# A change to a kernel

A Trainium2 kernel in raw Bass. Each change is traced through the code before it is run; then its result is given, and at the end why.

## The inputs

From the reference program:

~~~python
D_MODEL = 1024
BATCH = 1
SEQ = 1024
DEPTH = 1
CHUNK = 64
Q_BLOCK = 128
NORM_EPS = 1e-6
GDN_HEADS = 4
GDN_HEAD_DIM = 128
GDN_WIDTH = GDN_HEADS * GDN_HEAD_DIM
CONV_WIDTH = 4
MLA_HEADS = 8
MLA_NOPE_DIM = 64
MLA_ROPE_DIM = 32
MLA_V_DIM = 64
MLA_Q_RANK = 256
MLA_KV_RANK = 128
MLA_WIDTH = MLA_HEADS * MLA_V_DIM
ROPE_THETA = 10000.0
MIX_WIDTH = GDN_WIDTH + MLA_WIDTH
D_FF = 4 * D_MODEL
IN_SIZES = (GDN_WIDTH, GDN_WIDTH, GDN_WIDTH, GDN_WIDTH, GDN_HEADS, GDN_HEADS,
            MLA_Q_RANK, MLA_KV_RANK, MLA_ROPE_DIM)
IN_WIDTH = 4 * GDN_WIDTH + 2 * GDN_HEADS + MLA_Q_RANK + MLA_KV_RANK + MLA_ROPE_DIM
CONV_WIDTH_2 = 512
CONV_GROUPS = 8
CONV_TAPS = 3
N_HEADS = 8
HEAD_DIM = 64
ATTN_WIDTH = N_HEADS * HEAD_DIM
D_FF_2 = 4 * D_MODEL
N_MOD = 6
EPS = 1e-6
IN_COLS = 3 * CONV_WIDTH_2 + 3 * ATTN_WIDTH + 2 * D_MODEL
_drawn_inputs = setup_inputs
def setup_inputs(seed=0):
    out = dict(first_inputs(seed))
    for name, value in second_inputs(seed + 1).items():
        if name != "x":
            out[name + "_2"] = value
    return out
def setup_inputs(seed=0):
    import zlib
    import numpy as np
    out = dict(_drawn_inputs(seed))
    spreads = {}
    factors = {'q_norm': 3.555,
     'b_ada_2': 5.437,
     'g_post_mix_2': 4.236,
     'g_pre_mlp_2': 4.196,
     'g_post_mlp_2': 4.137}
    for name, (base, spread) in spreads.items():
        noise = np.random.default_rng([zlib.crc32(name.encode()), seed]).standard_normal(out[name].shape)
        drawn = base * np.exp(spread * noise) if base else spread * noise
        out[name] = __import__('jax').numpy.asarray(drawn.astype(out[name].dtype))
    for name, factor in factors.items():
        out[name] = (out[name] * factor).astype(out[name].dtype)
    return out
~~~

## The kernel

This version passes the check below. Parts that the changes do not touch are left out, as marked.

~~~python
import math
from contextlib import ExitStack
import concourse.bass as bass
import numpy as np
from concourse import mybir
F32 = mybir.dt.float32
F32R = mybir.dt.float32r
I32 = mybir.dt.int32
ALU = mybir.AluOpType
ACT = mybir.ActivationFunctionType
AX_X = mybir.AxisListType.X
P = 128
# ... lines 13 to 20 left out
CHUNK = 64
# ... lines 22 to 42 left out
SB_DIM = 64
# ... lines 44 to 83 left out
SUM_AT = {x: n + 1 for n, x in enumerate(SUM_ORDER)}
ADA_SHARE = [3, 4] * 6 + [3, 3]
DOWN_ORDER = (1, 2, 5, 6, 3, 7, 4)
DOWN_GROUP = {1: 0, 2: 0, 6: 0, 5: 1, 3: 1, 7: 1, 4: 1}
DOWN_TOTAL = 7 * FFN_CHUNKS
LATER = {
    "up_prod": ("mla_scores", 64), "down_done": ("mla_turned", 96), "early_prod": ("mla_pv", 32), "up_hi_done": ("mla_exp_done", 66),
    "down_hi": ("mla_pt_done", 96), "up_copied": ("conv_tanh_done", 12), "early_copied": ("decay_done", 8), "t_hi_done": ("o_inter_done", 16),
    "up_squared": ("o_ss_done", 9), "early_squared": ("lat_done", 8), "up_lo_done": ("s_dec_done", 15), "up_sum_done": ("level_done", 40),
    "down_t_lo": ("o_rstd_done", 8), "down_t_sum": ("p_decay_done", 8), "up_out": ("v_new_done", 16), "up_hid": ("gdn_turn_read", 24),
    "early_out": ("a_t_done", 8), "early_hid": ("tr0_done", 8), "t_lo_done": ("t_last_done", 8), "t_sum_done": ("mla_max_done", 65),
    "down_s_lo": ("gdn_out_done", 8), "down_s_sum": ("o_taken", 9), "down_taken": ("conv_silu_done", 12), "ada_scaled": ("tail_prod", 7),
    "mid_stored": ("consts_in", 16), "hid_early_stored": ("pos_in", 16), "up_raw_in0": ("vec_in", 160), "up_raw_in1": ("mla_w_in", 640),
# ... lines 97 to 103 stand in the diff
}
FROM = {name: count for name, (first, count) in LATER.items()}
def ada_tiles(s):
    first = sum(ADA_SHARE[:s])
    return range(first, first + (ADA_SHARE[s] if s < len(ADA_SHARE) else 0))
def ada_part_tiles(u, p):
    if u >= 2 and p in (1, 5):
        return ada_tiles(u - 2)[:2] if p == 1 else ada_tiles(u - 2)[2:]
    return ()
def ada_step_tile(u, p):
    n = {1: 0, 5: 1, 2: 2, 7: 3}.get(p)
    return ada_tiles(u - 1)[n:n + 1] if 1 <= u <= len(ADA_SHARE) and n is not None else ()
def down_before(i):
# ... lines 117 to 152 left out
def in_sum(u, p):
# ... lines 154 to 181 left out
def sb_piece(u, f):
    return 3 * (u // 2) + u % 2 + f
def sb_read(i, u, h, f):
    return 2 * SB_PIECES * i + 6 * (u // 2) + 2 * (u % 2) + (1 + u % 2) * h + f + 1
def sb_column(i, t):
    u = SB_ORDERS[i].index(t)
    return sorted(SB_ORDERS[i][u // 4 * 4:u // 4 * 4 + 4]).index(t) * P
def sb_runs(i, half):
    tiles = sorted(SB_ORDERS[i][4 * half:4 * half + 4])
    cuts = [n for n in range(4) if n == 0 or tiles[n] != tiles[n - 1] + 1] + [4]
    return [(tiles[a] * P, a * P, (b - a) * P) for a, b in zip(cuts, cuts[1:])]
def sb_group_tile(g):
    i, rest = divmod(g, SB_GROUPS)
# ... lines 195 to 201 stand in the diff
    return slice(g * CHUNK, (g + 1) * CHUNK)
MLA_PAIRS = MLA_HEADS // 2
MLA_CHUNKS = 6
MLA_STEPS = (0, 1, 3, 4, 5, 7)
MLA_BANKS = (1, 3, 1, 3, 7, 7)
MLA_FIRST_BANKS = (7, 0, 1, 2, 3, 6)
MLA_FIRST_FEATS = (2, 4, 4, 4, 5, 6)
LAT_GROUPS = ((0, 0), (1, 0), (0, 1), (1, 1), (2, 0), (2, 1), (3, 0), (3, 1))
LAT_BANKS = (7, 0, 1, 2, 3, 6, 4, 5)
V_BANKS = (4, 5, 7, 0, 1, 2, 3, 6)
def mla_chunk_count(i, n):
    return MLA_CHUNKS * i + n + 1 if i < 2 else (MLA_CHUNKS + 2) * i - 3 + n + 1 + (1 if n >= 2 else 0)
def mla_sum_count(i, half):
# ... lines 215 to 227 left out
LEVELS = (1, 2, 4, 8, 16, 32)
C_LEVEL = 640
C_ID64 = C_LEVEL + CHUNK * len(LEVELS)
C_CSUM64 = C_ID64 + CHUNK
C_KEYCAP = C_CSUM64 + CHUNK
# ... lines 233 to 236 left out
N_CONST = C_QUARTER_ANGLE + 1
# ... lines 238 to 244 left out
def constants():
    c = np.zeros((P, N_CONST), np.float32)
    r, k = np.arange(P)[:, None], np.arange(P)[None, :]
    same = r // CHUNK == k // CHUNK
# ... lines 249 to 253 left out
    for n, s in enumerate(LEVELS):
        c[:, C_LEVEL + n * CHUNK:C_LEVEL + (n + 1) * CHUNK] = ((k[:, :CHUNK] // s) % 2 == 1) & (r % CHUNK // s == k[:, :CHUNK] // s - 1)
    c[:, C_KEYCAP:C_KEYCAP + P] = np.where(k < r, 0.0, SB_MASKED)
    c[:, C_ID64:C_ID64 + CHUNK] = r % CHUNK == k[:, :CHUNK]
    c[:, C_CSUM64:C_CSUM64 + CHUNK] = r % CHUNK <= k[:, :CHUNK]
# ... lines 259 to 266 left out
class Ring:
    SLOTS = 4
    def __init__(self, sem, total, raws, his, los, after=None):
# ... lines 270 to 294 left out
    def split(self, pool, n0, trips, j, width=1024):
# ... lines 296 to 302 left out
        pool.tensor_tensor(self.lo[s][:, 0:width], self.raw[r][:, 0:width], self.hi[s][:, 0:width].bitcast(F32),
                           ALU.subtract).then_inc(self.split_done, 1)
    def split_high(self, act, j):
        r, s = j % self.nraw, j % self.nslab
        act.wait_ge(self.raw_full[r], self.fills[r] * 16 + 16 * (j // self.nraw) + 16)
        act.copy(self.hi[s][:], self.raw[r][:]).then_inc(self.hi_done, 1)
    def split_low(self, dve, j):
        r, s = j % self.nraw, j % self.nslab
        dve.wait_ge(self.hi_done, self.base + j + 1)
        dve.tensor_tensor(self.lo[s][:], self.raw[r][:], self.hi[s][:].bitcast(F32), ALU.subtract).then_inc(self.split_done, 1)
# ... lines 313 to 329 left out
def two_blocks(nc, d, out):
    ctx = ExitStack()
    with ctx:
        sems = {}
        def sem(name):
            first = LATER[name][0] if name in LATER else name
            if first not in sems:
                sems[first] = ctx.enter_context(nc.semaphore(first))
            return sems[first]
# ... lines 339 to 342 left out
        consts = sb("consts", 0, [P, N_CONST])
# ... lines 344 to 351 left out
        ident = consts[:, C_ID:C_ID + P]
        ones = consts[:, C_ONES:C_ONES + P]
# ... lines 354 to 419 left out
        def blocks(name, kb):
            return [sb(f"{name}{a}", kb + a, [P, GDN_BLOCKS, CHUNK]) for a in range(2)]
        k_w, v_b, u_s, w_t, k_d, o_i = (tile_pair(n, kb) for n, kb in (
            ("k_w", 25), ("v_b", 29), ("u", 41), ("w_T", 45), ("k_dec", 49), ("o_inter", 53)))
        e_d, a_t, m_s, t_f = ([blocks(f"{n}{x}_", kb + 2 * x) for x in range(2)]
                              for n, kb in (("decay", 89), ("a_T", 93), ("a_level", 97), ("t_inv", 101)))
        t_r = [blocks(f"t_inv_T{x}_", 105 + 2 * x) for x in range(3)]
        y_s, p_t = blocks("level_y", 111), blocks("p_T", 113)
        def t_home(i):
            return (0, 2, 1)[i % 3]
        def t_slot(i, n):
            return (t_home(i), t_home(i - 1) if i else 1)[n % 2]
# ... lines 432 to 485 left out
        ps = ctx.enter_context(nc.psum_tensor("ps", [P, 8, HALF], F32))
# ... lines 487 to 533 left out
        def by_block(rows, q):
            return rows.rearrange("p (h q c) -> p h q c", h=2, q=2)[:, :, q, :]
# ... lines 536 to 541 left out
        def t_operand(p, w, h, ops, rows):
# ... lines 543 to 547 left out
            return rows[:, r:r + 4, c:c + 256]
# ... lines 549 to 604 left out
        def _(sp):
# ... lines 606 to 612 left out
            sp.dma_start(consts[:], d["consts"]).then_inc(sem("consts_in"), 16)
# ... lines 614 to 818 left out
        def _(pool):
# ... lines 820 to 849 left out
            pool.wait_ge(sem("lat_sq_done"), 2 * NT)
# ... lines 851 to 863 left out
            def each_block(mask):
                return consts[:, mask:mask + CHUNK].unsqueeze(1).broadcast_to([P, GDN_BLOCKS, CHUNK])
            def gdn_levels(i, n):
                for a in range(2):
# ... lines 868 to 870 left out
                    pool.tensor_tensor(m_s[(n + i) % 2][a][:], a_t[i % 2][a][:], each_block(C_LEVEL + n * CHUNK), ALU.mult)\
# ... lines 872 to 940 left out
        def _(pe):
# ... lines 942 to 1000 left out
            pe.transpose(ps[:, 4, 0:N_VEC], vec_rows[0:N_VEC, :], consts[0:N_VEC, C_ID:C_ID + N_VEC])
            pe.transpose(ps[:, 4, 256:256 + N_VEC2], vec2_rows[0:N_VEC2, :], consts[0:N_VEC2, C_ID:C_ID + N_VEC2])\
# ... lines 1003 to 1032 left out
            def decay_sum(n, lhs, rows):
                return pe.matmul(ps[:, 7, n * n_gh:(n + 1) * n_gh], consts[rows, lhs:lhs + P], la[rows, :], start=True, stop=True)
            decay_sum(0, C_ONES, slice(0, CHUNK))
# ... lines 1036 to 1040 left out
            decay_sum(3, C_ONES, slice(CHUNK, P)).then_inc(sem("cumsum_prod"), 1)
# ... lines 1042 to 1072 left out
            def mla_scores(i, s):
                t, h = s // 2, s % 2
                n = (t + 1) * P
                if s == 0:
                    pe.wait_ge(sem("proj_read"), 8 * i + 9)
                    pe.wait_ge(sem("mla_rope_done"), 2 * i + 2)
                    if i < 2:
                        pe.wait_ge(sem("mla_k_rope_done"), 2 * i + 2)
                elif s in (8, 9) and i < MLA_PAIRS - 1:
                    pe.wait_ge(sem("mla_rope_done"), 2 * i + s - 5)
# ... lines 1083 to 1136 left out
            for n in range(MLA_CHUNKS):
                pe.wait_ge(sem("lat_feat_done"), MLA_FIRST_FEATS[n])
# ... lines 1139 to 1141 left out
            for t, b in enumerate(V_BANKS):
                name, count = (("mla_k_rope_done", 1), ("mla_k_rope_done", 1), ("proj_read", 3), ("proj_read", 5),
                               ("mla_rope_done", 1), ("mla_rope_done", 2), ("proj_read", 7), ("proj_read", 9))[t]
# ... lines 1145 to 1160 left out
            def chunk_cols(i, a, c):
                return slice((2 * i + a) * P + c * CHUNK, (2 * i + a) * P + (c + 1) * CHUNK)
            def block_products(bank, lhs, rhs, width, signal):
                for h, c, g in gdn_blocks():
                    n = 2 * h + c
                    mm = pe.matmul(ps[gdn_half(g), bank, n * width:(n + 1) * width], lhs(2 * g + h, c, gdn_half(g), n),
                                   rhs(2 * g + h, c, gdn_half(g), n), start=True, stop=True)
                mm.then_inc(sem(signal), 1)
            def gdn_prepare(i, a):
                b, t = GDN_FIRST_BANKS[a] if i == 0 else 4, 2 * i + a
                if i == 0 and a == 0:
                    pe.wait_ge(sem("g_scales_done"), 2)
                elif i and a == 0:
                    pe.wait_ge(sem("gdn_turn_read"), 6 * i - 6)
                elif i:
                    pe.wait_ge(sem("a_t_done"), 2 * i + 1)
                for h in range(2):
                    for g in range(2):
                        la = g_la[:, t, 2 * g + h:2 * g + h + 1].broadcast_to([P, CHUNK])
                        pe.matmul(ps[gdn_half(g), b, (2 + h) * P:(3 + h) * P], la, consts[:, C_CSUM:C_CSUM + P],
# ... lines 1181 to 1192 stand in the diff
                pe.wait_ge(sem("wu_done"), 4 * i + 2 * a + 2)
                for h in range(2):
                    for g in range(2):
                        mm = pe.matmul(ps[gdn_half(g), 5, h * P:(h + 1) * P], w_t[a][:, 2 * g + h, c * CHUNK:(c + 1) * CHUNK],
                                       state[c][:, 2 * g + h, :], start=True, stop=True)
                mm.then_inc(sem("ws_prod"), 1)
                for h in range(2):
                    for g in range(2):
                        mm = pe.matmul(ps[gdn_half(g), 6, (2 + h) * P:(3 + h) * P], qkv[:, 2 * g + h, chunk_cols(i, a, c)],
                                       state[c][:, 2 * g + h, :], start=True, stop=True)
                mm.then_inc(sem("qs_prod"), 1)
            def gdn_state_update(i, k, last=False):
                a, c = k // 2, k % 2
# ... lines 1206 to 1222 left out
            def gdn_turns(i, a):
# ... lines 1224 to 1230 left out
                block_products(5, lambda h, c, rows, n: qkv[:, 2 * GDN_HEADS + h, chunk_cols(i, a, c)],
                               lambda h, c, rows, n: ident, P, "gdn_turned")
                if a:
                    pe.wait_ge(sem("gdn_turn_read"), 6 * i + 2)
                block_products(6, lambda h, c, rows, n: qkv[:, GDN_HEADS + h, chunk_cols(i, a, c)],
                               lambda h, c, rows, n: qkv[:, h, chunk_cols(i, a, c)], CHUNK, "gdn_turned")
# ... lines 1237 to 1240 left out
                block_products(4, lambda h, c, rows, n: qkv[:, GDN_HEADS + h, chunk_cols(i, a, c)],
                               lambda h, c, rows, n: ident, P, "gdn_turned")
            def gdn_pair(i):
                more = i < GDN_PAIRS - 1
                if i:
                    pe.wait_ge(sem("wu_done"), 4 * i)
                for n in range(1, len(LEVELS)):
                    old, f_old, last = t_slot(i, n - 1), (n - 1 + i) % 2, n == len(LEVELS) - 1
                    if more and n in (2, 4):
                        gdn_prepare(i + 1, n // 2 - 1)
                    if i and not last:
                        gdn_state_products(i - 1, n - 1)
                    for a in range(2):
                        pe.wait_ge(sem("level_done"), 10 * i + (2 * (n - 1) + a + 1))
                        if n == 1:
                            pe.wait_ge(sem("t0_done"), 2 * i + a + 1)
                        else:
                            pe.wait_ge(sem("t_done"), 8 * i + (2 * (n - 2) + a + 1))
                        block_products(a, lambda h, c, rows, b: m_s[(n + i) % 2][a][rows, b, :],
                                       lambda h, c, rows, b: t_f[f_old][a][rows, b, :], CHUNK, "y_prod")
                    if i and not last:
                        gdn_state_update(i - 1, n - 1)
                    if last:
# ... lines 1264 to 1285 stand in the diff
                                mm = pe.matmul(ps[:, 2 + g, h * P + c * CHUNK:h * P + (c + 1) * CHUNK], k_w[a][gdn_half(g), 2 * h + c, :],
                                               t_r[t_slot(i, 5)][a][gdn_half(g), 2 * h + c, :], start=True, stop=True)
                    mm.then_inc(sem("wu_prod"), 1)
                    block_products(a, lambda h, c, rows, b: t_r[t_slot(i, 5)][a][rows, b, :],
# ... lines 1290 to 1297 stand in the diff
                for k in (2 * j, 2 * j + 1):
                    o, w = ps[:, 4 * c + t, :], slice(k % 2 * HALF, (k % 2 + 1) * HALF)
                    a = slice((4 * half + t) * P, (4 * half + t + 1) * P)
                    pe.matmul(o, a_hi[:, k, a], hi[:, w], start=(k == 0), stop=False)
                    pe.matmul(o, a_lo[:, k, a], hi[:, w], start=False, stop=False)
                    mm = pe.matmul(o, a_hi[:, k, a], lo[:, w], start=False, stop=(k == KD - 1))
                return mm
            for i in range(GDN_PAIRS):
                gdn_pair(i)
            for k in range(4):
                gdn_state_products(GDN_PAIRS - 1, k)
                pe.wait_ge(sem("gdn_out_done"), len(EARLY))
                pe.wait_ge(sem("wu_done"), 4 * GDN_PAIRS - (2 if k == 0 else 0))
                turn("mixt", mix, 0, lambda n: None, GDN_HEADS, ks=(k,))
# ... lines 1312 to 1457 left out
            def in_product(n):
# ... lines 1459 to 1461 left out
                if u == 0:
                    if p in (4, 5, 6, 7):
                        pe.wait_ge(sem("it_lo"), FROM["it_lo"] + IN_T_AT[1, p])
# ... lines 1465 to 1500 left out
            def sb_scores(i, u, f):
# ... lines 1502 to 1511 left out
                for h in range(2):
                    rows = slice(h * SB_DIM, (h + 1) * SB_DIM)
                    pe.matmul(ps[:, 2 * (q % 2) + h, 0:w], qf[rows, t * P:(t + 1) * P],
                              kf[rows, f * HALF:f * HALF + w], start=True, stop=True).then_inc(sem("sb_scores"), 1)
# ... lines 1516 to 1604 left out
        def _(act):
# ... lines 1606 to 1622 left out
            def norm_full(tag, h, hi, scale=None, bias=None, nk=KD, ks=None):
                for k in ks or range(nk):
# ... lines 1625 to 1631 left out
                    else:
                        ins = act.copy(hi[:, k, h * HALF:(h + 1) * HALF], bank)
                    ins.then_inc(sem("turn_read"), 1)
            for h, tiles in enumerate((EARLY, LATE)):
# ... lines 1636 to 1638 left out
                if h == 0:
                    act.wait_ge(sem("vec_turned"), 1)
                    act.copy(vec[:], ps[:, 4, 0:N_VEC]).then_inc(sem("vec_cols_done"), 1)
                    act.copy(vec2[:], ps[:, 4, 256:256 + N_VEC2]).then_inc(sem("vec_cols_done"), 1)
# ... lines 1643 to 1652 left out
            for t in range(NT):
# ... lines 1654 to 1657 left out
                act.copy(lat[:, t, 0:TAIL_W], ps[:, t, 0:TAIL_W]).then_inc(sem("lat_done"), 1)
            for t in range(NT):
                act.wait_ge(sem("lat_done"), t + 1)
                if t >= 2:
                    act.wait_ge(sem("lat_sq_done"), 2 * t - 2)
                act.activation(lat_junk[t % 2][:, 0:Q_RANK], lat[:, t, LAT_CQ:LAT_CKV], ACT.Square,
                               accum_out=lat_ss[:, t:t + 1]).then_inc(sem("lat_sq_done"), 1)
                act.activation(lat_junk[t % 2][:, Q_RANK:], lat[:, t, LAT_CKV:LAT_KR], ACT.Square,
                               accum_out=lat_ss[:, NT + t:NT + t + 1]).then_inc(sem("lat_sq_done"), 1)
# ... lines 1667 to 1675 left out
            def conv_panel(i, j):
# ... lines 1677 to 1681 left out
                act.copy(xpad[:, CONV_W - 1:CONV_W - 1 + HALF], ps[:, b, :])
                R2.panel_done(act, 3 * i, j)
                act.copy(xpad[:, CONV_W - 1 + HALF:], ps[:, b + 1, :]).then_inc(sem("conv_in_done"), 1)
                if last:
                    for n in range(6):
# ... lines 1687 to 1690 left out
                        act.activation(dst, ps[:, LAT_BANKS[n], :], ACT.Copy, scale=vec[:, gain:gain + 1])\
                            .then_inc(sem("lat_feat_done"), 1)
# ... lines 1693 to 1709 left out
            act.copy(g_cum[:].rearrange("p t h -> p (t h)"), ps[:, 7, n_gh:2 * n_gh]).then_inc(sem("cumsum_done"), 1)
            act.copy(g_tot[:].rearrange("p t h -> p (t h)"), ps[:, 7, 2 * n_gh:3 * n_gh]).then_inc(sem("cumsum_done"), 1)
# ... lines 1712 to 1721 left out
            def mla_take(i, n):
                cols = slice(n % 2 * HALF, (n % 2 + 1) * HALF)
                act.wait_ge(sem("mla_proj"), mla_chunk_count(i, n))
                for h in range(2):
                    act.copy((q_f if n < 2 else k_f)[i % 2][h][0:NOPE, cols],
# ... lines 1727 to 1736 left out
            def mla_probs_out(i, s):
                for n, g in enumerate(sb_groups(s)):
# ... lines 1739 to 1742 left out
                    act.copy(probs_t[g % 4][:, 0:w], ps[:, 4 + g % 2, 0:w]).then_inc(sem("mla_pt_done"), 1)
            def mla_out(i, half):
                act.wait_ge(sem("mla_pv"), NT * i + 4 * half + 4)
                act.copy(o_f[:, i, half * HALF:(half + 1) * HALF], ps[:, 6, :]).then_inc(sem("mla_o_copied"), 1)
# ... lines 1747 to 1760 left out
            for t, b in enumerate(V_BANKS):
                act.wait_ge(sem("v_prod"), t + 1)
                act.copy(v_t[:, t, :, :].rearrange("p h e -> p (h e)"), ps[:, b, :]).then_inc(sem("v_done"), 1)
# ... lines 1764 to 1776 left out
            def block_bank(b, half=0):
                return ps[:, b, 2 * P * half:2 * P * (half + 1)].rearrange("p (n t) -> p n t", n=GDN_BLOCKS)
            def gdn_inter(i, k):
                a, c = k // 2, k % 2
                act.wait_ge(sem("qs_prod"), 4 * i + k + 1)
                act.wait_ge(sem("o_taken"), 2 * i + a)
                for h in range(2):
                    n = 2 * h + c
                    ins = act.activation(o_i[a][:, n, :], ps[:, 6, (2 + h) * P:(3 + h) * P], ACT.Copy,
                                         scale=g_blk[:, G_EG, 2 * i + a, n:n + 1])
                ins.then_inc(sem("o_inter_done"), 1)
            def gdn_decay(i, a):
                b, e = GDN_FIRST_BANKS[a] if i == 0 else 4, e_d[i % 2][a]
                act.wait_ge(sem("kk_prod"), 2 * i + a + 2)
                for n in range(GDN_BLOCKS):
                    ins = act.activation(e[:, n, :], block_bank(b, 1)[:, n, :], ACT.Relu,
                                         bias=g_blk[:, G_CUM, 2 * i + a, n:n + 1], scale=-1.0)
# ... lines 1794 to 1802 stand in the diff
                    if i and n < len(LEVELS) - 1:
                        gdn_inter(i - 1, n - 1)
                    for a in range(2):
                        act.wait_ge(sem("y_prod"), 10 * i + (2 * (n - 1) + a + 1))
                        act.copy(y_s[a][:], block_bank(a)).then_inc(sem("y_done"), 1)
                    if i and n == 3:
# ... lines 1809 to 1817 stand in the diff
                    act.wait_ge(sem("wu_prod"), 4 * i + 2 * a + 1)
                    act.copy(w_t[a][:].rearrange("p (g h) t -> p g (h t)", g=2), ps[:, 2:4, 0:2 * P]).then_inc(sem("wu_done"), 1)
                    act.wait_ge(sem("wu_prod"), 4 * i + 2 * a + 2)
                    act.copy(gdn_flat(u_s[a]), ps[:, a, :]).then_inc(sem("wu_done"), 1)
# ... lines 1822 to 1829 stand in the diff
                act.copy(mixt_hi[:, GDN_HEADS + i, :], o_f[:, i, :]).then_inc(sem("mla_o_copied"), 1)
            act.wait_ge(sem("wu_prod"), 4 * GDN_PAIRS)
            act.wait_ge(sem("mla_o_done"), 2 * MLA_PAIRS + 1)
            for k in range(4):
                gdn_inter(GDN_PAIRS - 1, k)
                norm_full("mixt", 0, mixt_hi, nk=GDN_HEADS, ks=(k,))
                if k < 2:
                    mla_hi(k)
                elif k == 2:
                    gdn_squares(GDN_PAIRS - 1, 0)
            gdn_squares(GDN_PAIRS - 1, 1)
            for i in range(2, MLA_PAIRS):
                mla_hi(i)
            norm_full("mixt", 1, mixt_hi, nk=GDN_HEADS)
            def up_hi_part(run, ring, u, p):
# ... lines 1845 to 1851 left out
                act.copy(up_hi[slot][:], up_source(u, p)).then_inc(sem("up_hi_done"), 1)
# ... lines 1853 to 1865 left out
            def t_hi_part(run, pre, h, p):
# ... lines 1867 to 1872 left out
                act.copy(t_operand(p, 0, h, t_ops, act_hi), src).then_inc(sem("t_hi_done"), 1)
            def out_projection(ring, run, post, pre, scale, bias=None):
                def take(half, c, t):
# ... lines 1876 to 1879 left out
                    act.copy(acc[:, 4 * half + t, c * HALF:(c + 1) * HALF], ps[:, 4 * c + t, :]).then_inc(sem("mixed_done"), 1)
                def early_copy(n, p):
# ... lines 1882 to 1887 left out
                    else:
                        act.copy(up_temp[:, 4 + n, HALF:768], bank).then_inc(sem("early_copied"), 1)
# ... lines 1890 to 1950 left out
            def ffn_up(run, ring, pre):
# ... lines 1952 to 1959 left out
                def copy(u, p):
                    n = COPY_AT[u, p]
                    bank = ps[:, up_bank(u, p), :]
                    cols = slice(0 if u else 256, HALF)
                    act.wait_ge(sem("up_prod"), FROM["up_prod"] + n0 + UP_AT[u, p] + 1)
                    if p == 4:
                        if u >= 2:
                            hid_stored(act, run, u - 2)
                        to = hid_cols(u, 1, 0) if u else up_hid[0][:, 1, HALF:HALF + 256]
                        src = bank.rearrange("p (h c) -> p h c", h=2) if u else bank[:, cols]
                        act.activation(to, src, ACT.Relu).then_inc(sem("up_copied"), 1)
                        act.wait_ge(sem("up_copied"), FROM["up_copied"] + c0 + n)
                        act.activation(to, to, ACT.Square).then_inc(sem("up_squared"), 1)
                    else:
                        if u >= 2:
                            act.wait_ge(sem("up_out"), FROM["up_out"] + o0 + OUT_AT[u - 2, {1: 2, 6: 3, 7: 5}[p]])
                        act.copy(up_part[u % 2][p][:, cols], bank[:, cols]).then_inc(sem("up_copied"), 1)
                t_hi_part(run, pre, 1, 2)
                copy(0, 1)
# ... lines 1979 to 1983 left out
                for n, (u, p) in enumerate(UP_ORDER):
                    if n and p in (1, 6, 7, 4):
                        copy(u, p)
# ... lines 1987 to 1992 left out
                    if run == 0:
                        for m in ada_step_tile(u, p):
                            scale_ada(m)
                        if (u, p) == (FFN_STEPS - 1, 7):
                            act.wait_ge(sem("ada_used"), ADA_TILES + 2)
                            act.copy(mod[:], ps[:, 6, 0:ADA_TILES]).then_inc(sem("ada_read"), 1)
                store(FFN_STEPS - 1)
            def down_hi(run, i):
# ... lines 2001 to 2011 left out
                act.copy(down_ops[i % 2]["s_hi"], down_a[a]).then_inc(sem("down_hi"), 1)
# ... lines 2013 to 2016 left out
                act.copy(down_ops[i % 2]["t_hi"], down_b[b]).then_inc(sem("down_hi"), 1)
# ... lines 2018 to 2058 left out
            def it_hi(h, p):
                act.wait_ge(sem("it_sum"), FROM["it_sum"] + IN_T_AT[h, p])
                act.copy(t_operand(p, 0, h, t_ops, act_hi), t_operand(p, 1, h, t_sums, act_lo_f)).then_inc(sem("it_hi"), 1)
            def in_high(n):
# ... lines 2063 to 2066 left out
                else:
                    act.wait_ge(sem("in_sum"), FROM["in_sum"] + IN_SUM_AT[u, p])
                act.copy(up_hi[n % UP_SLOTS][:], in_source(u, p)).then_inc(sem("in_hi"), 1)
            def v2_take(h):
                for t in range(4 * h, 4 * h + 4):
# ... lines 2072 to 2075 left out
                    act.copy(v2_out[h][:, t % 4, :], ps[:, t % 4 if h else 4 + t, :]).then_inc(sem("v2_done"), 1)
# ... lines 2077 to 2083 left out
            for p in (7, 6, 4):
                it_hi(0, p)
            for p in (7, 6, 4):
                it_hi(1, p)
# ... lines 2088 to 2090 left out
            for h in range(2):
                it_hi(h, 5)
            def in_copy(u, p):
# ... lines 2094 to 2099 left out
                else:
                    if u >= 2:
                        act.wait_ge(sem("in_out"), FROM["in_out"] + IN_OUT_AT[u - 2, {1: 2, 6: 3, 7: 5}[p]])
                    act.copy(up_part[u % 2][p][:], bank).then_inc(sem("in_copied"), 1)
            def in_store(u):
                act.wait_ge(sem("in_copied"), FROM["in_copied"] + IN_COPY_AT[u, 4])
                act.wait_ge(sem("in_out"), FROM["in_out"] + max(IN_OUT_AT[u, p] for p in (2, 5, 3)))
                if u >= IN_GATES:
                    act.activation(hid_cols(u, 1, 1), hid_cols(u, 1, 1), ACT.Sigmoid)
                    act.activation(up_hid[u % 2][:, 0, :], up_hid[u % 2][:, 0, :], ACT.Sigmoid).then_inc(sem("in_gated"), 1)
                    act.wait_ge(sem("in_gated"), FROM["in_gated"] + u - IN_GATES + 1)
# ... lines 2111 to 2143 left out
            def sb_weights_out(i, s):
                for n, g in enumerate(sb_turns(s)):
# ... lines 2146 to 2149 left out
                    act.copy(sb_at[g % SB_AT_SLOTS][:, 0:w], ps[:, SB_TURN_BANKS[g % 2], 0:w]).then_inc(sem("sb_at_done"), 1)
            def sb_out(i, half):
                act.wait_ge(sem("sb_pv"), NT * i + 4 * half + 4)
                for to, col, w in sb_runs(i, half):
                    mm = act.copy(o2[:, i, to:to + w], ps[:, 6, col:col + w])
                mm.then_inc(sem("sb_o_done"), 1)
            def o2_high(i):
                act.wait_ge(sem("sb_o_done"), 2 * i + 4)
                act.copy(o2_hi[i][:], o2[:, i, :]).then_inc(sem("o2_hi_done"), 1)
            def sb_step(step):
# ... lines 2160 to 2170 left out
                if 5 <= step < 5 + CONV2_PANELS:
                    c = step - 5
                    act.wait_ge(sem("y_in"), FROM["y_in"] + 16)
                    act.copy(y_hi[:, c, :], y_in[:, c, :]).then_inc(sem("c2_hi_done"), 1)
# ... lines 2175 to 2180 left out
            def merged_high(k):
                act.wait_ge(sem("m_done"), k + 1)
                act.copy(act_hi[:, k, :], merged[:, k, :]).then_inc(sem("merged_hi_done"), 1)
# ... lines 2184 to 2200 left out
        def _(dve):
            ch = Chain(dve, sem("dve_chain"))
            def norm_split(tag, h, hi, lo, gain=None, nk=KD, ks=None):
                cols = slice(h * HALF, (h + 1) * HALF)
                for k in ks or range(nk):
                    n = h * nk + k
                    bank, upper = ps[:, turn_bank(tag, h, k), :], hi[:, k, cols].bitcast(F32)
                    if tag in SHIFTED:
# ... lines 2209 to 2213 left out
                        ins = dve.tensor_tensor(lo[:, k, cols], value, upper, ALU.subtract)
                    else:
                        dve.wait_ge(sem("turn_read"), TURNS[tag] + n + 1)
                        if gain:
                            ins = dve.scalar_tensor_tensor(lo[:, k, cols], bank, gain(k), upper, ALU.mult, ALU.subtract)
                        else:
                            ins = dve.tensor_tensor(lo[:, k, cols], bank, upper, ALU.subtract)
# ... lines 2221 to 2241 left out
            ch.link(dve.tensor_scalar(ang[rot, :], ang[rot, :], consts[rot, C_FREQ:C_FREQ + 1], None, ALU.mult))
            ch.link(dve.tensor_scalar(turns[rot, :], ang[rot, :], 1.0 / TWO_PI, consts[rot, C_QUARTER:C_QUARTER + 1],
                                      ALU.mult, ALU.add))
            ch.link(dve.tensor_scalar(turns[rot, :], turns[rot, :], ROUND, ROUND, ALU.add, ALU.subtract))
# ... lines 2246 to 2249 left out
            ch.link(dve.tensor_scalar(trig[rot, :], trig[rot, :], consts[rot, C_QUARTER_ANGLE:C_QUARTER_ANGLE + 1],
# ... lines 2251 to 2260 left out
            ch.link(dve.scalar_tensor_tensor(g_exp[:], g_u[:], -1.0, g_exp[:], ALU.add, ALU.subtract))
# ... lines 2262 to 2264 left out
            ch.link(dve.tensor_tensor(g_sp[:], g_sp[:], g_exp[:], ALU.subtract))
# ... lines 2266 to 2270 left out
            dve.wait_ge(sem("lat_sq_done"), 2 * NT)
# ... lines 2272 to 2321 left out
            ch.link(dve.tensor_scalar(trig[rot, :], trig[rot, :], consts[rot, C_SIGN:C_SIGN + 1], None, ALU.mult))
            dve.wait_ge(sem("cumsum_done"), 2)
            dve.tensor_tensor(g_ekd[:], g_tot[:], g_cum[:], ALU.subtract).then_inc(sem("g_tail_done"), 1)
# ... lines 2325 to 2328 left out
            def mla_rotate(i, n):
# ... lines 2330 to 2337 left out
                ins.then_inc(sem("mla_rope_done"), 1)
                dve.wait_ge(sem("mla_rope_done"), 2 * i + n + 1)
            def mla_max(i, s):
# ... lines 2341 to 2344 left out
                ch.link(dve.memset(z[0:CHUNK, n - CHUNK:n], -1e30))
# ... lines 2346 to 2402 left out
            def each_head(mask):
                return consts[:, mask:mask + P].unsqueeze(1).broadcast_to([P, GDN_HEADS, P])
            def bank(n):
                return ps[:, n, :].rearrange("p (h t) -> p h t", h=GDN_HEADS)
            def by_block(scale, t, n=P):
                return g_blk[:, scale, t, :].unsqueeze(2).broadcast_to([P, GDN_BLOCKS, n])
            def each_block(mask):
                return consts[:, mask:mask + CHUNK].unsqueeze(1).broadcast_to([P, GDN_BLOCKS, CHUNK])
            def block_bank(b, half=0):
                return ps[:, b, 2 * P * half:2 * P * (half + 1)].rearrange("p (n t) -> p n t", n=GDN_BLOCKS)
            def gdn_system(i, a):
                e, at, tr = e_d[i % 2][a], a_t[i % 2][a], t_r[t_slot(i, 0)][a]
                b = GDN_FIRST_BANKS[a] if i == 0 else 4
                dve.wait_ge(sem("decay_done"), 2 * i + a + 1)
                ch.link(dve.tensor_tensor(e[:], e[:], by_block(G_KEY, 2 * i + a, CHUNK), ALU.mult))
                dve.wait_ge(sem("kk_prod"), 2 * i + a + 2)
                dve.tensor_tensor(at[:], block_bank(b), e[:], ALU.mult).then_inc(sem("a_t_done"), 1)
# ... lines 2420 to 2425 stand in the diff
                dve.tensor_tensor(v_n[:], u_s[a][:, c::2, :], ps[:, 5, 0:2 * P].rearrange("p (h e) -> p h e", h=2), ALU.subtract)\
                    .then_inc(sem("v_new_done"), 1)
            def gdn_new_state(i, k):
                dve.wait_ge(sem("ds_prod"), 4 * i + k + 1)
                dve.wait_ge(sem("s_dec_done"), 4 * i + k + 1)
                dve.tensor_tensor(state[1 - k % 2][:].rearrange("p (g h) e -> p g (h e)", g=2),
                                  s_dec[:].rearrange("p (g h) e -> p g (h e)", g=2), ps[:, 5:7, 0:2 * P], ALU.add)\
                    .then_inc(sem("state_done"), 1)
            def gdn_take_out(i, a):
                dve.wait_ge(sem("o_prod"), 2 * i + a + 1)
                dve.wait_ge(sem("o_inter_done"), 4 * i + 2 * a + 2)
                dve.tensor_tensor(o_s[:], bank(7), o_i[a][:], ALU.add).then_inc(sem("o_taken"), 1)
            def gdn_out(i, a):
                t = 2 * i + a
                dve.wait_ge(sem("o_rstd_done"), t + 1)
                for c in range(2):
                    for g in range(2):
                        ins = dve.tensor_tensor(o_n[gdn_half(c), 2 * g:2 * g + 2, :], o_s[gdn_half(g), c::2, :],
                                                o_rstd[gdn_half(g), c::2].unsqueeze(2).broadcast_to([CHUNK, 2, P]), ALU.mult)
# ... lines 2445 to 2449 left out
            def gdn_scaled(i, a):
# ... lines 2451 to 2455 left out
                dve.tensor_tensor(p_t[a][:], block_bank(6), e_d[i % 2][a][:], ALU.mult).then_inc(sem("gdn_turn_read"), 1)
                dve.wait_ge(sem("gdn_turned"), 6 * i + 3 * a + 3)
                dve.tensor_tensor(k_w[a][:], bank(4), by_block(G_EG, t), ALU.mult)
                dve.tensor_tensor(k_d[a][:], bank(4), by_block(G_CD, t), ALU.mult).then_inc(sem("gdn_turn_read"), 1)
            def gdn_pair(i):
                more = i < GDN_PAIRS - 1
                if i:
                    dve.wait_ge(sem("wu_prod"), 4 * i)
                for n in range(1, len(LEVELS)):
                    old, new, f_new, last = t_slot(i, n - 1), t_slot(i, n), (n + i) % 2, n == len(LEVELS) - 1
                    if i and not last:
                        gdn_new_values(i - 1, n - 1)
                    if more and n in (2, 4):
                        gdn_system(i + 1, n // 2 - 1)
                    if i >= 2 and n == 1:
# ... lines 2471 to 2487 stand in the diff
                        gdn_out(i - 1, 0)
                        gdn_take_out(i - 1, 1)
                gdn_scaled(i, 1)
# ... lines 2491 to 2496 stand in the diff
                gdn_new_values(GDN_PAIRS - 1, k)
                if k == 0:
                    gdn_out(GDN_PAIRS - 2, 1)
                else:
                    norm_split("mixt", 0, mixt_hi, mixt_lo, nk=GDN_HEADS, ks=(k - 1,))
                if k < 3:
                    gdn_new_state(GDN_PAIRS - 1, k)
                if k == 1:
                    gdn_take_out(GDN_PAIRS - 1, 0)
            norm_split("mixt", 0, mixt_hi, mixt_lo, nk=GDN_HEADS, ks=(3,))
            gdn_out(GDN_PAIRS - 1, 0)
            gdn_take_out(GDN_PAIRS - 1, 1)
            def mla_low(i):
                dve.wait_ge(sem("mla_o_copied"), 2 * MLA_PAIRS + i + 1)
                dve.tensor_tensor(mixt_lo[:, GDN_HEADS + i, :], o_f[:, i, :], mixt_hi[:, GDN_HEADS + i, :].bitcast(F32), ALU.subtract)\
# ... lines 2512 to 2530 left out
            def up_low(run, u, p):
# ... lines 2532 to 2534 left out
                dve.tensor_tensor(up_lo[slot][:], up_source(u, p), up_hi[slot][:].bitcast(F32), ALU.subtract)\
                    .then_inc(sem("up_lo_done"), 1)
            def up_add(run, ring, u, s):
# ... lines 2538 to 2545 left out
                elif s == 2:
                    dve.wait_ge(sem("up_sum_done"), FROM["up_sum_done"] + s0 + SUM_AT[u, 1])
                    ins = dve.tensor_tensor(to[:], up_sum[UP_AT[u, 5] % UP_SLOTS][:], up_block(u, 0, 0), ALU.subtract)
                elif s == 3:
                    ins = dve.tensor_tensor(to[:], up_block(u, 0, 0), up_block(u, 1, 0), ALU.subtract)
                else:
                    dve.wait_ge(sem("up_sum_done"), FROM["up_sum_done"] + s0 + SUM_AT[u, 2])
                    ins = dve.tensor_tensor(to[:], up_block(u, 0, 1), up_sum2[:], ALU.subtract)
                ins.then_inc(sem("up_sum_done"), 1)
            def t_low(run, h, p):
# ... lines 2556 to 2558 left out
                dve.tensor_tensor(t_operand(p, 1, h, t_ops, act_lo), src, t_operand(p, 0, h, t_ops, act_hi).bitcast(F32), ALU.subtract)\
                    .then_inc(sem("t_lo_done"), 1)
            def t_total(run, pre, h, p):
# ... lines 2562 to 2570 left out
                dve.tensor_tensor(added(p), x, y, ALU.subtract).then_inc(sem("t_sum_done"), 1)
# ... lines 2572 to 2682 left out
            def down_lo(run, i, sides="st"):
                ops, sources = down_ops[i % 2], down_sources(i % 7)
                for n, side in enumerate("st"):
                    if side in sides:
                        dve.wait_ge(sem("down_hi"), FROM["down_hi"] + 2 * (DOWN_TOTAL * run + i) + n + 1)
                        dve.tensor_tensor(ops[side + "_lo"], (down_a, down_b)[n][sources[n]], ops[side + "_hi"].bitcast(F32), ALU.subtract)\
                            .then_inc(sem(f"down_{side}_lo"), 1)
            def down_s(run, c, s):
                n, out, x, y, op = {1: (1, 0, 21, 22, ALU.add), 2: (2, 0, 0, 11, ALU.subtract),
                                    4: (3, 12, 12, 0, ALU.subtract), 3: (4, 21, 11, 21, ALU.subtract)}[s]
# ... lines 2693 to 2698 left out
            def down_t(run, c, s):
# ... lines 2700 to 2705 left out
                dve.tensor_tensor(down_b[out], down_b[x], down_b[y], ALU.subtract).then_inc(sem("down_t_sum"), 1)
# ... lines 2707 to 2813 left out
            def it_total(h, p):
                x, y, op = {7: (it_value(h, 1, 1), it_value(h, 0, 1), ALU.subtract),
                            6: (t_operand(7, 1, h, t_sums, act_lo_f), it_value(h, 0, 0), ALU.add),
                            4: (it_value(h, 1, 0), t_operand(6, 1, h, t_sums, act_lo_f), ALU.subtract),
                            5: (it_value(h, 0, 1), it_value(h, 0, 0), ALU.subtract)}[p]
# ... lines 2819 to 2822 left out
            def it_low(h, p):
                dve.wait_ge(sem("it_hi"), FROM["it_hi"] + IN_T_AT[h, p])
                dve.tensor_tensor(t_operand(p, 1, h, t_ops, act_lo), t_operand(p, 1, h, t_sums, act_lo_f),
                                  t_operand(p, 0, h, t_ops, act_hi).bitcast(F32), ALU.subtract).then_inc(sem("it_lo"), 1)
            def in_add(u, p):
# ... lines 2828 to 2833 left out
                elif p == 6:
                    dve.wait_ge(sem("in_sum"), FROM["in_sum"] + IN_SUM_AT[u, 5])
                    x, y, op = up_sum[IN_AT[u, 5] % UP_SLOTS][:], in_block(u, 0, 0), ALU.subtract
                elif p == 7:
                    x, y, op = in_block(u, 0, 0), in_block(u, 1, 0), ALU.subtract
                else:
                    dve.wait_ge(sem("in_sum"), FROM["in_sum"] + IN_SUM_AT[u, 6])
                    x, y, op = in_block(u, 0, 1), up_sum2[:], ALU.subtract
                dve.tensor_tensor(to[:], x, y, op).then_inc(sem("in_sum"), 1)
            def in_low(n):
                u, p = IN_ORDER[n]
                dve.wait_ge(sem("in_hi"), FROM["in_hi"] + n + 1)
                dve.tensor_tensor(up_lo[n % UP_SLOTS][:], in_source(u, p), up_hi[n % UP_SLOTS][:].bitcast(F32), ALU.subtract)\
# ... lines 2847 to 2917 left out
            def sb_mask(i, u):
# ... lines 2919 to 2921 left out
                dve.tensor_tensor(diagonal, diagonal, consts[:, C_KEYCAP:C_KEYCAP + P].unsqueeze(1).broadcast_to([P, 2, P]), ALU.add)\
# ... lines 2923 to 2938 left out
            def o2_low(i):
                dve.wait_ge(sem("o2_hi_done"), i + 1)
                dve.tensor_tensor(o2_lo[:, i, :], o2[:, i, :], o2_hi[i][:].bitcast(F32), ALU.subtract).then_inc(sem("o2_split"), 1)
            def sb_step(step):
# ... lines 2943 to 2953 left out
                if 5 <= step < 5 + CONV2_PANELS:
                    c = step - 5
                    dve.wait_ge(sem("c2_hi_done"), c + 1)
                    dve.tensor_tensor(y_lo[:, c, :], y_in[:, c, :], y_hi[:, c, :].bitcast(F32), ALU.subtract).then_inc(sem("c2_split"), 1)
# ... lines 2958 to 2965 left out
            def gate_diag(run):
                col = mod[:, (2 + 3 * run) * KD:(3 + 3 * run) * KD]
                dve.tensor_tensor(diag[:], consts[:, C_ID:C_ID + P].unsqueeze(1).broadcast_to([P, KD, P]),
# ... lines 2969 to 2975 left out
            def merged_low(k):
                dve.wait_ge(sem("merged_hi_done"), k + 1)
                dve.tensor_tensor(act_lo[:, k, :], merged[:, k, :], act_hi[:, k, :].bitcast(F32), ALU.subtract)\
# ... lines 2979 to 2996 left out
def kernel(**inputs):
# ... lines 2998 to 3001 left out
    for name, value in list(inputs.items()) + [("consts", constants())]:
# ... lines 3003 to 3009 left out
~~~

## The check

Each version is built for the chip and then run in the instruction-level simulator with its race detector on. The run must end, and the outputs must be finite and agree with the reference within bounds. A version can fail by a data race, a semaphore race, a deadlock, NaN or inf, wrong values, a read of memory that it has not written, or a refusal by the build. The simulator fills memory that was never written with NaN and refuses most reads of bytes that still belong to an earlier tile.

## Change 1, to the kernel above

~~~diff
--- before.py
+++ after.py
@@ -97,7 +97,7 @@
     "x_added": ("wu_done", 16), "hid_stored0": ("w_kv_in", 16), "hid_stored1": ("gdn_vec_in", 48),
     "y_stored": ("x1_stored", 128), "in_raw0": ("ada_in0", 384), "in_raw1": ("ada_in1", 384),
     "in_prod": ("z_prod", 32), "in_copied": ("y_done", 40), "in_out": ("t_done", 32), "in_hi": ("t0_done", 8), "in_lo": ("state_done", 16),
-    "in_sum": ("zt_prod", 40), "in_gated": ("lat_feat_done", 6), "it_hi": ("lat_sq_done", 16), "it_lo": ("mla_rope_done", 8),
+    "in_sum": ("zt_prod", 8), "in_gated": ("lat_feat_done", 6), "it_hi": ("lat_sq_done", 16), "it_lo": ("mla_rope_done", 8),
     "it_sum": ("mla_k_rope_done", 4), "in_conv": ("o_ms_done", 8), "c_done": ("v_done", 8), "c_prod": ("qs_prod", 16),
     "in_stored0": ("ws_prod", 16), "in_stored1": ("gdn_turned", 24), "v_stored": ("lat_turned", 8), "qk_first": ("v_prod", 8),
     "qk_in": ("wu_prod", 16), "y_in": ("o_prod", 8), "gate_in0": ("decay_arg_done", 8), "gate_in1": ("ds_prod", 15),
@@ -195,7 +195,7 @@
     return NT * i + next(s // 2 for s in range(SB_ITEMS) if rest in sb_groups(s))
 GDN_PAIRS = NT // 2
 GDN_BLOCKS = 2 * GDN_HEADS // 2
-GDN_FIRST_BANKS = (4, 0)
+GDN_FIRST_BANKS = (4, 5)
 def gdn_blocks():
     return [(h, c, g) for h in range(2) for c in range(2) for g in range(2)]
 def gdn_half(g):
@@ -1181,12 +1181,6 @@
                                   start=True, stop=True)
                 k = lambda h, c, rows, n: qkv[:, GDN_HEADS + h, chunk_cols(i, a, c)]
                 block_products(b, k, k, CHUNK, "kk_prod")
-            def gdn_first_turn(i, a):
-                pe.wait_ge(sem("tr0_done"), 2 * i + a + 1)
-                if i:
-                    pe.wait_ge(sem("t_done"), 8 * i - 2 + a + 1)
-                block_products(2 + a, lambda h, c, rows, n: t_r[t_slot(i, 0)][a][rows, n, :],
-                               lambda h, c, rows, n: consts[rows, C_ID64:C_ID64 + CHUNK], CHUNK, "t0_turned")
             def gdn_state_products(i, k):
                 a, c = k // 2, k % 2
                 pe.wait_ge(sem("state_done"), 4 * i + k + 1)
@@ -1264,22 +1258,20 @@
                         gdn_turns(i, 0)
                     for a in range(2):
                         pe.wait_ge(sem("y_done"), 10 * i + (2 * (n - 1) + a + 1))
-                        block_products(a, lambda h, c, rows, b: y_s[a][rows, b, :],
-                                       lambda h, c, rows, b: t_r[old][a][rows, b, :], CHUNK, "zt_prod")
-                        if not last:
+                        if n > 1:
+                            pe.wait_ge(sem("tr_done"), 8 * i + (2 * (n - 2) + a + 1))
+                        if last:
+                            block_products(a, lambda h, c, rows, b: y_s[a][rows, b, :],
+                                           lambda h, c, rows, b: t_r[old][a][rows, b, :], CHUNK, "zt_prod")
+                        else:
                             block_products(2 + a, lambda h, c, rows, b: t_r[old][a][rows, b, :],
                                            lambda h, c, rows, b: y_s[a][rows, b, :], CHUNK, "z_prod")
-                if more:
-                    for a in range(2):
-                        gdn_first_turn(i + 1, a)
                 gdn_turns(i, 1)
                 for a in range(2):
                     pe.wait_ge(sem("t_last_done"), 2 * i + a + 1)
                     pe.wait_ge(sem("gdn_turn_read"), 6 * i + 3 * a + 3)
                     if a:
                         pe.wait_ge(sem("wu_done"), 4 * i + 1)
-                    elif more:
-                        pe.wait_ge(sem("t0_done"), 2 * i + 4)
                     for c in range(2):
                         for h in range(2):
                             for g in range(2):
@@ -1290,8 +1282,6 @@
                                    lambda h, c, rows, b: v_b[a][rows, b, :], P, "wu_prod")
             for a in range(2):
                 gdn_prepare(0, a)
-            for a in range(2):
-                gdn_first_turn(0, a)
             def out_tile(ring, m, t, a_hi, a_lo):
                 half, c, j = m // 8, m // 4 % 2, m % 4
                 hi, lo = ring.hi[m % ring.nslab], ring.lo[m % ring.nslab]
@@ -1794,9 +1784,6 @@
                 ins.then_inc(sem("decay_arg_done"), 1)
                 act.wait_ge(sem("decay_arg_done"), 2 * i + a + 1)
                 act.activation(e[:], e[:], ACT.Exp, scale=-1.0).then_inc(sem("decay_done"), 1)
-            def gdn_first(i, a):
-                act.wait_ge(sem("t0_turned"), 2 * i + a + 1)
-                act.copy(t_f[i % 2][a][:], block_bank(2 + a)).then_inc(sem("t0_done"), 1)
             def gdn_pair(i):
                 more = i < GDN_PAIRS - 1
                 for n in range(1, len(LEVELS)):
@@ -1809,9 +1796,6 @@
                         gdn_squares(i - 1, 0)
                     if more and n in (1, 3):
                         gdn_decay(i + 1, n // 2)
-                if more:
-                    for a in range(2):
-                        gdn_first(i + 1, a)
                 if i:
                     gdn_squares(i - 1, 1)
                 for a in range(2):
@@ -1822,8 +1806,6 @@
             act.wait_ge(sem("g_scales_done"), 2)
             for a in range(2):
                 gdn_decay(0, a)
-            for a in range(2):
-                gdn_first(0, a)
             for i in range(GDN_PAIRS):
                 gdn_pair(i)
             def mla_hi(i):
@@ -2420,6 +2402,14 @@
                 dve.wait_ge(sem("a_t_done"), 2 * i + a + 1)
                 ch.link(dve.tensor_tensor(tr[:], at[:], each_block(C_LEVEL), ALU.mult))
                 dve.tensor_tensor(tr[:], each_block(C_ID64), tr[:], ALU.subtract).then_inc(sem("tr0_done"), 1)
+            def gdn_first_turn(i, a):
+                dve.wait_ge(sem("tr0_done"), 2 * i + a + 1)
+                dve.transpose(t_f[i % 2][a][:].rearrange("p n t -> p (n t)"), t_r[t_slot(i, 0)][a][:].rearrange("p n t -> p (n t)"))\
+                    .then_inc(sem("t0_done"), 1)
+            def gdn_level_turn(i, n, a):
+                dve.wait_ge(sem("t_done"), 8 * i + (2 * (n - 1) + a + 1))
+                dve.transpose(t_r[t_slot(i, n)][a][:].rearrange("p n t -> p (n t)"), t_f[(n + i) % 2][a][:].rearrange("p n t -> p (n t)"))\
+                    .then_inc(sem("tr_done"), 1)
             def gdn_new_values(i, k):
                 a, c = k // 2, k % 2
                 dve.wait_ge(sem("ws_prod"), 4 * i + k + 1)
@@ -2471,17 +2461,22 @@
                         gdn_out(i - 2, 1)
                     if last:
                         gdn_scaled(i, 0)
+                    if i and not last:
+                        gdn_new_state(i - 1, n - 1)
                     for a in range(2):
-                        dve.wait_ge(sem("zt_prod"), 10 * i + (2 * (n - 1) + a + 1))
-                        ins = dve.tensor_tensor(t_r[new][a][:], t_r[old][a][:], block_bank(a), ALU.subtract)
                         if last:
-                            ins.then_inc(sem("t_last_done"), 1)
+                            dve.wait_ge(sem("zt_prod"), 2 * i + a + 1)
+                            dve.wait_ge(sem("tr_done"), 8 * i + 6 + a + 1)
+                            dve.tensor_tensor(t_r[new][a][:], t_r[old][a][:], block_bank(a), ALU.subtract).then_inc(sem("t_last_done"), 1)
                         else:
                             dve.wait_ge(sem("z_prod"), 8 * i + (2 * (n - 1) + a + 1))
                             dve.tensor_tensor(t_f[f_new][a][:], t_f[1 - f_new][a][:], block_bank(2 + a), ALU.subtract)\
                                 .then_inc(sem("t_done"), 1)
-                            if a == 0 and i:
-                                gdn_new_state(i - 1, n - 1)
+                    for a in range(2):
+                        if not last:
+                            gdn_level_turn(i, n, a)
+                        elif more:
+                            gdn_first_turn(i + 1, a)
                     if i and n == 2:
                         gdn_take_out(i - 1, 0)
                     if i and n == 4:
@@ -2491,6 +2486,7 @@
             dve.memset(state[0][:], 0.0).then_inc(sem("state_done"), 1)
             for a in range(2):
                 gdn_system(0, a)
+                gdn_first_turn(0, a)
             for i in range(GDN_PAIRS):
                 gdn_pair(i)
             for k in range(4):
~~~

### Trace

1. Diff, hunk by hunk.
- `LATER`: base of `in_sum` on `zt_prod` goes 40 to 8.
- `GDN_FIRST_BANKS` becomes `(4, 5)`: pair 0, a=1 prepares in PSUM bank 5 instead of 0.
- PE: `gdn_first_turn` (banks 2, 3, `t0_turned`) is removed.
- PE `gdn_pair`: new `tr_done` wait for n > 1; `zt_prod` products only when last, `z_prod` otherwise; the `t0_done` wait at the `wu` products goes; the pair-0 first-turn calls go.
- ACT: `gdn_first` (copy to `t_f`, `t0_done`) and its calls are removed.
- DVE: new `gdn_first_turn` (`t_r` to `t_f`, `t0_done`) and `gdn_level_turn` (`t_f` to `t_r`, `tr_done`) by `dve.transpose`.
- DVE `gdn_pair`: `gdn_new_state` moves ahead of the subtractions; `t_r` is subtracted only when last; the transposes follow. Startup calls `gdn_first_turn(0, a)`.

2. Counts. `zt_prod` now fires only at n=5, twice a pair: 8 in all. DVE waits `2 * i + a + 1`, so 1,2 for pair 0 and 7,8 for pair 3; base 8 agrees. `z_prod` stays 8 a pair, 32. `t0_done` stays 2 a pair: startup gives 2, pairs 0 to 2 give 6; 8 matches `in_hi`. `tr_done` gets 2 for each n=1..4, 8 a pair; PE at n=2 waits 8i+1+a, at n=5 waits 8i+7+a, and DVE's last wait `8 * i + 6 + a + 1` is the same. `t0_turned` has no printed user left. One name goes and one comes, so the semaphore number does not grow.

3. Does a VectorE transpose do the job? The Trainium skill's VectorE page says its transpose works in 32×32 blocks only, while each system here is 64×64. A transpose that leaves the off-diagonal 32×32 blocks in place is wrong for a full 64×64 matrix, so the contents at each call matter. `t_r` at level 0 is `C_ID64` minus a mask with s=1: 2×2 diagonal blocks. Level n uses the mask `(k // s) % 2 == 1` with `r // s == k // s - 1`, s = 2^n. At n=4, s=16, the nonzero pairs are (0,1) and (2,3) of 16-blocks, both inside one 32-block. So T after n=4 is block diagonal in 32×32 blocks, and the off-diagonal ones hold zeros. Only n=5, s=32, crosses, and there the code keeps PE: `if last: block_products(a, ... "zt_prod")`, with no level turn. Columns n*64 and half starts 0 and 64 are multiples of 32, so the block grid aligns. The values are right.

4. Operand legality. Both operands are SBUF tiles [128, 256] of the same kind, both starting at partition 0, and both dims divide by 32. There is one input, so no two-quadrant hazard. The declarations of `t_f` and `t_r` go through `blocks`, whose dtype line is left out, and the Trainium skill does not say which dtypes this transpose takes. That remains a small risk.

5. Read after write on `t_f` and `t_r`. PE at n=1 waits `t0_done` before reading `t_f[i % 2]`; the transpose itself waits `tr0_done`, so `t_r[t_slot(i, 0)]` is ready too for the z product. At n=2 PE waits `t_done` for y and `tr_done` for z. DVE's own read `t_f[1 - f_new]` at n=1 comes after `z_prod`, which follows PE's `t0_done` wait. `gdn_level_turn` waits `t_done` for the subtraction just issued. The last subtraction reads `t_r[old]` after its `tr_done` wait. Every RAW pair, same-engine ones included, has a semaphore.

6. Overwrites. `gdn_level_turn(i, n, a)` writes the slot holding level n-2's result, read by z at n-1. DVE has waited `z_prod` for n already. For n=1, i=1: slot `t_home(0)`=0, holding pair 0's level 4, read by zt; DVE waited `zt_prod` in pair 0, and its own reader there precedes `t_last_done`, which PE waited for. `gdn_system(i+1)` at i=1 writes home 1, holding pair 0's final inverse; `dve.wait_ge(sem("wu_prod"), 4 * i)` covers it. `t_f[f_new]` at n was read by y at n-1, by the subtraction at n-1 and by the turn at n-2; y precedes `z_prod` n on PE, where matmuls complete in program order, and z at n waited `tr_done` of n-1. `gdn_first_turn(i+1)` writes `t_f[(i + 1) % 2]`, level 3's buffer, last read by y at n=4 and the n=4 subtraction, and both lie behind the waits for `z_prod` and `tr_done`.

7. Banks 0 to 3. Bank a: y at n is copied by ACT (`y_done` waited before z), then reused at n+1. At n=5 zt overwrites y after `y_done`; u in the same bank waits `t_last_done`. Banks 2 and 3: z at n+1 comes after `t_done` and `tr_done`; the `k_w` products come after `tr_done` 8i+7+a, which implies DVE's n=4 reads. The removed `t0_done` wait protected ACT's reads of 2 and 3, which no longer exist. The next pair starts after `wu_done` 4i.

8. Bank 5 in pair 0. `gdn_prepare(0, 1)` has no wait of its own. Earlier users of 5 are `V_BANKS[1]` and the probability turns `4 + g % 2`, the same pattern that uses bank 4. The waits of the MLA products are left out, so this rests on PE's pv needing `probs_t` from those copies. After it: ACT's decay reads bank 5, DVE waits `decay_done` then reads it, `a_t_done` rises, and PE's `level_done` wait at n=1 depends on it. The next bank-5 write, `gdn_turns(0, 0)`, is at n=5; state products start only with i=1.

9. Does the moved `gdn_new_state` lose an order? It reads `ps[:, 5:7, 0:2 * P]`, and ACT's `gdn_inter` reads bank 6 from column 256. Before, the `z_prod` wait put it behind `gdn_inter` through `y_done`. Now only `ds_prod` and `s_dec_done` stand before it. If PE's `gdn_state_update` did not wait for `o_inter_done`, two engines could read bank 6 together. Those lines, 1206 to 1222, are left out. But the tail loop calls `gdn_new_state(GDN_PAIRS - 1, k)` with no z wait while ACT runs `gdn_inter(GDN_PAIRS - 1, k)`, and PE itself writes bank 6 for `ds_prod`, so that update must already follow ACT's read for the given kernel to hold.

10. Deadlock. In pair i at n, PE issues state products, y, state update, then z. DVE issues new values, any system, new state, then waits z. New state needs `ds_prod`, which comes after y; y needs `t_done` n-1, already issued. z needs `tr_done` n-1, issued at the end of DVE's previous trip. `gdn_system(i+1, 0)` at n=2 needs ACT's decay, which needs PE's prepare at the head of n=2, and that precedes any n=2 DVE need. At n=5, `gdn_scaled(i, 0)` needs `gdn_turns(i, 0)`, issued before zt. No cycle appears. Pool's waits in lines 868 to 870 are unseen; its `m_s` buffer is read by y alone.

11. Weighing. No fault was found. The riskiest new access is the 32×32 transpose of 64×64 systems, closed by the `if last` branch and the level masks; remaining doubt lies in the transpose's dtype rule and the unseen waits. The forecast is that the version passes.

Verdict before the run: it passes the check (chance of passing: 77 in 100).

### Result

The version passed the check. It also gave the right result on a Trainium2 chip.

## Why change 1 passed

A near version failed with a data race:

~~~text
PsumBankConflict: PSUM bank conflict (core 0): PE WRITE(ps) and the earlier Activation READ(ps) both use PSUM bank 0, partitions 0-31, and nothing orders them: the earlier instruction is Activation instruction #337 and engine PE is only synchronized with Activation instructions through #333.
Prior Instruction I-17358 : ACT Activation out=[dt.float32@decay0_1_164_set+192:[[256, 128], [1, 64]]] in=[dt.float32@ps_set+448:[[4096, 128], [1, 64]], dt.float32@g_by_block_146_set+7:[[192, 128], [1, 1]], -1, 0] func=ActivationFunctionType.Relu  update:S[decay_arg_done]++1
[cut]
~~~

From that version to this one:

~~~diff
--- before.py
+++ after.py
@@ -196,5 +196,5 @@
 GDN_PAIRS = NT // 2
 GDN_BLOCKS = 2 * GDN_HEADS // 2
-GDN_FIRST_BANKS = (4, 0)
+GDN_FIRST_BANKS = (4, 5)
 def gdn_blocks():
     return [(h, c, g) for h in range(2) for c in range(2) for g in range(2)]
~~~

The weak point is pair 0 at the first level. `gdn_prepare(0, 1)` fills bank `GDN_FIRST_BANKS[1]`; ACT's `gdn_decay(0, 1)` and DVE's `gdn_system(0, 1)` read it. PE's first `y_prod` product, a = 0, writes bank 0.

In the passing kernel bank 0 was safe: before that product PE ran `gdn_first_turn(0, 1)`, which waits for `tr0_done` at 2, and DVE raises that after its `decay_done` wait for 2. ACT's `gdn_first` also followed both decays. The change removes both. `t0_done` at 1 now comes from DVE, straight after `gdn_system(0, 0)`, so it covers only the first decay.

The near version kept `(4, 0)`. Its message names a PE write and ACT's #337 in bank 0, with PE synchronized only through #333. #337 writes `decay0_1` at +192, the n = 3 Relu of `gdn_decay(0, 1)`; #333 is likely the Exp of `gdn_decay(0, 0)`.

`GDN_FIRST_BANKS = (4, 5)` moves those reads. Of the printed lines the next PE write to bank 5 is in `gdn_turns(0, 0)` at n = 5, after PE waited for `t0_done` at 2, behind both readers. The PSUM page's rule decides: two engines on one bank and quadrant must be ordered.

The trace in hindsight. Step 8 decided bank 5 by placing its next write at n = 5. It never says why bank 0 had to go, and step 11 names the transpose as riskiest.

Step 8 is false where it says "Earlier users of 5 are `V_BANKS[1]` and the probability turns": `LAT_BANKS` also ends in 5. Its link through `level_done` rests on left-out Pool lines; the printed `t0_done` wait for 2 closes it.

Steps 8, 9 and 10 lean on left-out lines, and step 9 argues from the passing code. The result settles step 4's dtype doubt and these orders for this version; the chip run shows the right result there.

To carry over. When a semaphore's producer moves to another engine, list the PSUM reads that the old producer's waits and queue order covered, and check the first later write to each of those banks.
